# A change to a kernel

A Trainium2 kernel in raw Bass. Each change is traced through the code before it is run; then its result is given, and at the end why.

## The inputs

From the reference program:

~~~python
D_MODEL = 1024
BATCH = 1
SEQ = 256
DEPTH = 1
N_META = 16
BLOCK = 128
PREFIX = BLOCK
N_PAD = PREFIX - N_META
ATT_HEADS = 16
ATT_KV_HEADS = 2
ATT_GROUP = ATT_HEADS // ATT_KV_HEADS
ATT_HEAD_DIM = 64
WINDOW = 128
RET_HEADS = 4
RET_KEY_DIM = 128
RET_VALUE_DIM = 256
ATT_Q_W = ATT_HEADS * ATT_HEAD_DIM
ATT_KV_W = ATT_KV_HEADS * ATT_HEAD_DIM
RET_QK_W = RET_HEADS * RET_KEY_DIM
RET_V_W = RET_HEADS * RET_VALUE_DIM
GATE_W = 2 * D_MODEL
SPLIT_POINTS = (ATT_Q_W,
                ATT_Q_W + ATT_KV_W,
                ATT_Q_W + 2 * ATT_KV_W,
                ATT_Q_W + 2 * ATT_KV_W + RET_QK_W,
                ATT_Q_W + 2 * ATT_KV_W + 2 * RET_QK_W,
                ATT_Q_W + 2 * ATT_KV_W + 2 * RET_QK_W + RET_V_W,
                ATT_Q_W + 2 * ATT_KV_W + 2 * RET_QK_W + 2 * RET_V_W)
IN_WIDTH = ATT_Q_W + 2 * ATT_KV_W + 2 * RET_QK_W + 2 * RET_V_W + GATE_W
N_EXPERTS = 32
TOP_K = 4
D_FF = 1024
SWIGLU_ALPHA = 1.702
SWIGLU_LIMIT = 7.0
EPS = 1e-5
def setup_inputs(seed: int = 0) -> dict:
    key = jax.random.key(seed)
    ks = jax.random.split(key, 20)
    f32 = jnp.float32
    nrm = lambda k, s, sc: jax.random.normal(k, s, f32) * sc
    return {
        "x": nrm(ks[0], (BATCH, SEQ, D_MODEL), 1.0),
        "meta_tokens": nrm(ks[1], (N_META, D_MODEL), 1.0),
        "mix_norm_gain": 1.0 + nrm(ks[2], (DEPTH, D_MODEL), 0.02),
        "w_in": nrm(ks[3], (DEPTH, D_MODEL, IN_WIDTH), D_MODEL ** -0.5),
        "q_norm_gain": 1.0 + nrm(ks[4], (DEPTH, ATT_HEAD_DIM), 0.02),
        "k_norm_gain": 1.0 + nrm(ks[5], (DEPTH, ATT_HEAD_DIM), 0.02),
        "attn_sinks": nrm(ks[6], (DEPTH, ATT_HEADS), 0.5),
        "w_attn_branch": nrm(ks[7], (DEPTH, ATT_Q_W, D_MODEL), ATT_Q_W ** -0.5),
        "w_ret_branch": nrm(ks[8], (DEPTH, RET_V_W, D_MODEL), RET_V_W ** -0.5),
        "w_out": nrm(ks[9], (DEPTH, D_MODEL, D_MODEL), D_MODEL ** -0.5),
        "ffn_norm_gain": 1.0 + nrm(ks[10], (DEPTH, D_MODEL), 0.02),
        "w_router": nrm(ks[11], (DEPTH, D_MODEL, N_EXPERTS), D_MODEL ** -0.5),
        "b_router": nrm(ks[12], (DEPTH, N_EXPERTS), 0.01),
        "w_gate_up": nrm(ks[13], (DEPTH, N_EXPERTS, D_MODEL, 2 * D_FF), D_MODEL ** -0.5),
        "b_gate_up": nrm(ks[14], (DEPTH, N_EXPERTS, 2 * D_FF), 0.01),
        "w_down": nrm(ks[15], (DEPTH, N_EXPERTS, D_FF, D_MODEL), D_FF ** -0.5),
        "b_down": nrm(ks[16], (DEPTH, N_EXPERTS, D_MODEL), 0.01),
    }
def setup_inputs(seed=0):
    import zlib
    import numpy as np
    out = dict(_drawn_inputs(seed))
    spreads = {}
    factors = {'q_norm_gain': 6.981,
     'k_norm_gain': 4.021,
     'b_router': 3.115,
     'b_gate_up': 8.0,
     'b_down': 8.0}
    for name, (base, spread) in spreads.items():
        noise = np.random.default_rng([zlib.crc32(name.encode()), seed]).standard_normal(out[name].shape)
        drawn = base * np.exp(spread * noise) if base else spread * noise
        out[name] = __import__('jax').numpy.asarray(drawn.astype(out[name].dtype))
    for name, factor in factors.items():
        out[name] = (out[name] * factor).astype(out[name].dtype)
    return out
~~~

## The kernel

This version passes the check below. Parts that the changes do not touch are left out, as marked.

~~~python
from contextlib import ExitStack
import numpy as np
import concourse.bass as bass
from concourse import mybir
F32 = mybir.dt.float32
I32 = mybir.dt.int32
U32 = mybir.dt.uint32
ALU = mybir.AluOpType
ACT = mybir.ActivationFunctionType
AX = mybir.AxisListType
P = 128
D = 1024
KC = D // P
META, TOK = 16, 256
ALL = META + TOK
# ... lines 16 to 18 left out
RH, RDK, RDV = 4, 128, 256
EXPERTS, TOPK, FF = 32, 4, 1024
# ... lines 21 to 25 left out
CAP = 64
B1K, B2K = META + BLK, META + 2 * BLK
SCW = B1K + B2K
# ... lines 29 to 35 left out
        for half in range(2):
            kind = ("k", "v")[half] if u == "kv" else u
            n = seen.get(kind, 0)
            table.append((kind, n))
            seen[kind] = n + 1
    return table
CHUNKS = chunk_table()
AT = {c: i for i, c in enumerate(CHUNKS)}
CONST_COLS = {}
# ... lines 45 to 51 stand in the diff
N_CONST = _const_layout()
N_CONST_EARLY = CONST_COLS["tri"][0]
PARAM_COLS = {}
def _param_layout():
    at = 0
    for name, n in (("mix_gain", KC), ("ffn_gain", KC), ("q_gain", 1), ("k_gain", 1), ("sinks", HEADS),
                    ("b_router", EXPERTS), ("w_router", KC * EXPERTS), ("b_gate_up", EXPERTS * 16)):
        PARAM_COLS[name] = (at, n)
        at += n
    return at
N_PARAM = _param_layout()
def constants():
    t = np.zeros((P, N_CONST), np.float64)
    def put(name, a):
        at, n = CONST_COLS[name]
        t[:a.shape[0], at:at + n] = a.reshape(a.shape[0], n)
    p = np.arange(P)
    put("ones", np.ones((P, P)))
    put("ident", np.eye(P))
    put("heads2", (p[:, None] // DH == p[None, :] // DH) * 1.0)
    put("halves", (p[:, None] // DH == np.arange(2)[None]) * 1.0)
    put("eps", np.full((P, 1), EPS))
    put("eps64", np.full((P, 1), DH * EPS))
    slope = 2.0 ** (-8.0 * np.arange(1, HEADS + 1) / HEADS)
    by_pair = np.stack([slope[:PAIRS], slope[PAIRS:]], 1)
# ... lines 77 to 83 stand in the diff
    put("alibi", np.concatenate([-(META + p[:, None] - m), near, -(META + BLK + p[:, None] - m), far, near], 1))
    gamma = 1.0 - 2.0 ** (-5.0 - np.arange(RH))
    q = np.arange(TOK)
    scale = RDK ** -0.5
    d1 = q[None, :] - p[:, None]
    put("decay", np.where(d1[:, None] >= 0, gamma[None, :, None] ** np.maximum(d1, 0)[:, None], 0.0) * scale)
    dm = META + q[None, :] - np.arange(META)[:, None]
    put("decay_meta", gamma[None, :, None] ** dm[:, None] * scale)
    return t.astype(np.float32)
def build(nc, xT, mix_w, consts, params, b_down, w_gate_up, w_down, out):
    with ExitStack() as ctx:
        def sem(name):
            return ctx.enter_context(nc.semaphore(name))
# ... lines 97 to 105 left out
        def cut(reg, at, shape, parts=P):
            n = int(np.prod(shape))
            v = reg[0:parts, at:at + n]
            if len(shape) == 2:
                return v.rearrange("p (a b) -> p a b", b=shape[1])
            if len(shape) == 3:
                return v.rearrange("p (a b c) -> p a b c", b=shape[1], c=shape[2])
            return v
        x_sb = cut(region(KC * ALL), 0, (KC, ALL))
        r_q = region(KC * TOK)
        qT, sig_rg, merged = (cut(r_q, 0, (KC, TOK)) for _ in range(3))
        u2tok = cut(r_q, 0, (2, D))
        at_att = cursor[0]
        r_att = region(KC * ALL)
        xsq, attT = cut(r_att, 0, (KC, ALL)), cut(r_att, 0, (PAIRS, TOK))
        e_gate, e_up = (cut(r_att, 1024 * i, (8, 2 * CAP)) for i in range(2))
        r_rg = region(KC * TOK)
        end_rg = cursor[0]
        rgT = cut(r_rg, 0, (KC, TOK))
        e_sig, e_act = (cut(r_rg, 1024 * i, (8, 2 * CAP)) for i in range(2))
        r_gate = region(4 * TOK)
        gate_sb, e_out = cut(r_gate, 0, (4, TOK)), cut(r_gate, 0, (D,))
        r_rq = region(RH * TOK + RH * ALL)
        rqT, rkT = cut(r_rq, 0, (RH, TOK)), cut(r_rq, RH * TOK, (RH, ALL))
        xeT = cut(r_rq, 0, (KC, 2 * CAP))
        rt = 1024
        logits, chosen, wgt, posm = (cut(r_rq, rt + 64 * i, (2, EXPERTS)) for i in range(4))
        top8 = cut(r_rq, rt + 256, (2, 8))
        top8i = cut(r_rq, rt + 272, (2, 8)).bitcast(U32)
        top8f = cut(r_rq, rt + 288, (2, 8))
# ... lines 136 to 142 stand in the diff
        k_two = cut(r_rv, 0, (ALL,))
        v_kv = cut(r_rv, 2 * ALL, (2, P))
        v_meta = cut(r_rv, 2 * ALL + 2 * P, (P,), META)
        rv_tok, rv_meta = cut(r_rv, 0, (2, D)), cut(r_rv, 2 * D, (D,), META)
        hsq = cut(r_rv, 0, (KC, TOK))
        part_sq, part_logit = (cut(r_rv, KC * TOK + i * TOK, (TOK,)) for i in range(2))
        gu_raw = cut(r_rv, 0, (16, P))
        r_p = region(2 * 2 * SCW + 4 * BLK + 6 * BLK)
        end_p = cursor[0]
        prob = cut(r_p, 0, (2, 2, SCW))
        probT_meta = cut(r_p, 4 * SCW, (4, BLK), META)
        probT = cut(r_p, 4 * SCW + 4 * BLK, (6, BLK))
        sel, selw, selwT = cut(r_p, 0, (2, 2 * CAP)), cut(r_p, 256, (2, 2 * CAP)), cut(r_p, 512, (TOK,))
        rs, rs_meta = cut(r_p, 0, (RH, 3 * BLK)), cut(r_p, RH * 3 * BLK, (RH, TOK), META)
        r_tmp = region(4 * 2 * TOK)
        tmp, sq = (cut(r_tmp, 1024 * i, (2, 2 * TOK)) for i in range(2))
# ... lines 159 to 161 left out
        b_dn = cut(region(D), 0, (D,), EXPERTS)
        at_con = cursor[0]
        con = region(N_CONST)
        r_u = region(KC * ALL)
        u_sb, u2T = cut(r_u, 0, (KC, ALL)), cut(r_u, 0, (KC, TOK))
        small = region(96)
        q_norm, q_rho, q_slope = (cut(small, 32 * i, (2, PAIRS, 2)) for i in range(3))
        v_tok = region(2)
        hit = r_gate[:, 0:2 * TOPK * EXPERTS].rearrange("p (t r e) -> p t r e", t=2, r=TOPK)
        soft = region(40)
        s_max, s_neg, s_sink, s_esink, s_sum, s_den, s_rec = (cut(soft, 4 * i, (2, 2)) for i in range(7))
        def const(name, parts=P):
            at, n = CONST_COLS[name]
            return con[0:parts, at:at + n]
        decay_at = at_con + CONST_COLS["decay"][0]
# ... lines 177 to 181 left out
        ones, ident = const("ones"), const("ident")
        decay = const("decay").rearrange("p (h q) -> p h q", h=RH)
        decay_meta = const("decay_meta", META).rearrange("p (h q) -> p h q", h=RH)
        sinks = param("sinks").rearrange("p (j x) -> p j x", x=2)
        w_rt = param("w_router").rearrange("p (k e) -> p k e", k=KC)
        b_gu = param("b_gate_up").rearrange("p (e c) -> p e c", e=EXPERTS)
        b_gu_quarter = param("b_gate_up").rearrange("p (e c a) -> p a (e c)", e=EXPERTS, a=4)
        slopes = const("slopes").rearrange("p (b j x) -> p b j x", b=2, x=2)
        ps = ctx.enter_context(nc.psum_tensor("ps", [P, 8, 512], F32))
        PROJ, SCORE, PT_META, PT, PV = 0, 2, 4, 5, 7
        COUNT, WT, LOGIT, BIAS = 2, 3, 3, 1
        GATE, UP, DOWN, ADD, Y = 0, 2, 4, 6, 4
        folded, folded_sq = ps[:, COUNT, TOK:TOK + 2 * EXPERTS], ps[:, PROJ, 0:2]
# ... lines 195 to 209 left out
        q_sq, q_stat, q_root, q_ready = sem("q_sq"), sem("q_stat"), sem("q_root"), sem("q_ready")
        scored, score_read, biased = sem("scored"), sem("score_read"), sem("biased")
        exped, prob_ready = sem("exped"), sem("prob_ready")
        turned, turn_read, att_done, att_read = sem("turned"), sem("turn_read"), sem("att_done"), sem("att_read")
        sig_done = sem("sig_done")
        rv_turned, rv_read = sem("rv_turned"), sem("rv_read")
        rscored, rscore_read = sem("rscored"), sem("rscore_read")
        ret_done, ret_sq, ret_stat, ret_root, ret_ready = (sem("ret_done"), sem("ret_sq"), sem("ret_stat"),
                                                          sem("ret_root"), sem("ret_ready"))
# ... lines 219 to 225 stand in the diff
        sel_ready, selw_placed, selw_ready = sem("sel_ready"), sem("selw_placed"), sem("selw_ready")
# ... lines 227 to 232 stand in the diff
        selw_turned, selwT_ready = sem("selw_turned"), sem("selwT_ready")
        summed, stored = sem("summed"), sem("stored")
        vec_step = sem("vec_step")
        def double(d):
            return ring[:, 2 * d:2 * d + 2].rearrange("p a b -> p (a b)")
        def first_place(q):
            if q in (3, 4):
                return spare[q - 3], spare_landed[q - 3], 16
            d = {0: 1, 1: 2, 2: 3, 5: 4, 6: 5, 7: 0}[q]
            return double(d), pair_landed[d], 16
        def place(m, q):
            if isinstance(m, int) and m == 0 and q == 0:
# ... lines 245 to 248 left out
        def _(sp):
# ... lines 250 to 255 left out
            def gate_up_source(lap, q):
                i, x = divmod(q, 2)
                return w_gate_up[bass.ds(2 * lap + x, 1), :, :].rearrange("o (i p j) n -> (o p) i (j n)", i=4, j=2)[:, i]
            def down_source(lap, q):
                g, x = divmod(q, 2)
                return w_down[bass.ds(2 * lap + x, 1), :, :].rearrange("o (g p j) n -> (o p) g (j n)", g=2, j=4)[:, g]
# ... lines 262 to 268 left out
            def first_units():
                for q in range(8):
                    if q < 3:
                        sp.wait_ge(proj_done, 2 * (27 + 2 * q + 1))
                    elif q < 5:
                        sp.wait_ge(proj_read, AT[("wr", KC - 1)] + 1)
# ... lines 275 to 322 left out
        def _(pe):
            mm, turn = nc.tensor.matmul, nc.tensor.transpose
            def project(c):
# ... lines 326 to 333 left out
                if kind == "wr" and i == 0:
                    pe.wait_ge(ret_ready, RH)
                if kind == "out" and i == 0:
                    pe.wait_ge(proj_read, c)
                w = ring[:, unit % SLOTS].rearrange("p (k n) -> p k n", k=KC)
                for k in range(KC):
# ... lines 340 to 349 left out
                    last = mm(ps[:, PROJ + half, 0:rhs.shape[-1]], w[:, k, half * P:(half + 1) * P], rhs,
                              start=(k == 0), stop=(k == KC - 1))
                last.then_inc(proj_done, 1)
            def mix_stats():
                for k in range(KC):
                    if k % 4 == 0:
                        pe.wait_ge(squared, k // 4 + 1)
                    last = mm(ps[:, SCORE, 0:ALL], ones, xsq[:, k], start=(k == 0), stop=(k == KC - 1))
                last.then_inc(mix_stat, 1)
            def mix_stats_by_token():
                for b in range(2):
                    for k in range(KC):
                        last = mm(ps[:, PV, 32 + b:33 + b], xsq[:, k, META + b * BLK:META + (b + 1) * BLK],
                                  ones[:, 0:1], start=(k == 0), stop=(k == KC - 1))
                last.then_inc(mix_stat, 1)
            def q_stats(j):
# ... lines 366 to 368 left out
                for b in range(2):
                    at = b * HEADS + 2 * j
                    last = mm(ps[:, PV, at:at + 2], sq[:, j % 2, b * BLK:(b + 1) * BLK], const("halves"),
                              start=True, stop=True)
                last.then_inc(q_stat, 1)
            def scores(j):
# ... lines 375 to 380 left out
                for x, f in enumerate(heads):
                    mm(ps[:, SCORE + x, 0:B1K], qT[f, j, 0:BLK], k_two[f, 0:B1K], start=True, stop=True)
                for x, f in enumerate(heads):
                    last = mm(ps[:, SCORE + x, B1K:SCW], qT[f, j, BLK:TOK], k_two[f, :], start=True, stop=True)
# ... lines 385 to 396 left out
            def attend(j):
# ... lines 398 to 403 left out
                for b in range(2):
                    for c in range(-1, b + 1):
                        for x in range(2):
                            f = slice(x * DH, (x + 1) * DH)
                            o = ps[f, PV, b * BLK:(b + 1) * BLK]
                            if c < 0:
                                mm(o, v_meta[:, f], probT_meta[:, 2 * b + x], start=True, stop=False)
                            else:
                                last = mm(o, v_kv[:, c, f], probT[:, 3 * x + b + c], start=False, stop=(c == b))
                last.then_inc(att_done, 1)
            def turn_value(i):
                bank = PT_META + i % 2
# ... lines 416 to 419 left out
                turn(ps[0:META, bank, 0:P], t[:, 0:META], ident)
                turn(ps[:, bank, P:2 * P], t[:, META:META + BLK], ident)
                turn(ps[:, bank, 2 * P:3 * P], t[:, META + BLK:ALL], ident).then_inc(rv_turned, 1)
            def ret_scores(h):
# ... lines 424 to 428 left out
                mm(ps[:, SCORE, 0:TOK], rkT[:, h, META:META + BLK], q, start=True, stop=True)
                mm(ps[:, SCORE, TOK:TOK + BLK], rkT[:, h, META + BLK:ALL], q[:, BLK:TOK], start=True, stop=True)
                mm(ps[0:META, SCORE + 1, 0:TOK], rkT[:, h, 0:META], q, start=True, stop=True).then_inc(rscored, 1)
            def ret_bank(h):
                return (SCORE, SCORE + 1, PT + 1, PV)[h]
            def retain(h):
                pe.wait_ge(rscore_read, RH)
                pe.wait_ge(rv_read, 2 * RH)
                bank = ret_bank(h)
                for v in range(2):
                    f = slice((2 * h + v) * P, (2 * h + v + 1) * P)
                    o = ps[:, bank, v * TOK:(v + 1) * TOK]
                    mm(o, rv_meta[:, f], rs_meta[:, h], start=True, stop=False, skip_group_check=True)
                    mm(o, rv_tok[:, 0, f], rs[:, h, 0:TOK], start=False, stop=False, skip_group_check=True)
                    last = mm(o[:, BLK:TOK], rv_tok[:, 1, f], rs[:, h, TOK:TOK + BLK], start=False, stop=True,
                              skip_group_check=True)
                last.then_inc(ret_done, 1)
            def ret_stats(h):
                pe.wait_ge(ret_sq, h + 1)
                bank = PT_META + h % 2
                if h >= 2:
                    pe.wait_ge(ret_root, h - 1)
                for v in range(2):
                    last = mm(ps[:, bank, 0:TOK], ones, sq[:, h % 2, v * TOK:(v + 1) * TOK], start=(v == 0), stop=(v == 1))
# ... lines 453 to 461 left out
            mm(ps[:, PT + 1, 0:ALL], const("heads2"), sq[:, 0, 0:ALL], start=True, stop=True).then_inc(k_stat, 1)
# ... lines 463 to 481 left out
            for h in range(RH):
# ... lines 483 to 489 left out
            turn_value(2 * RH - 1)
# ... lines 491 to 500 left out
            ret_stats(2)
            project(AT[("ga", 5)])
            ret_stats(3)
            for c in range(AT[("ga", 5)] + 1, AT[("out", 0)]):
                project(c)
            def route(g):
                pe.wait_ge(u2_ready, 4 * g + 4)
                for i in range(4):
                    mm(ps[EXPERTS * i:EXPERTS * (i + 1), LOGIT, 0:TOK], w_rt[:, 4 * g + i], u2T[:, 4 * g + i],
# ... lines 510 to 540 stand in the diff
            pe.wait_ge(chosen_ready, 1)
            mm(ps[:, COUNT, 0:EXPERTS], const("tri"), chosen[:, 0], start=True, stop=True)
            mm(ps[:, COUNT, EXPERTS:2 * EXPERTS], ones, chosen[:, 0], start=True, stop=False)
# ... lines 544 to 554 stand in the diff
                dst, arrived, value = where
# ... lines 556 to 565 stand in the diff
                        for b in range(4):
                            at = jj * 2048 + b * 512
                            for x, half in enumerate(halves):
                                last = mm(ps[half, GATE + b], xeT[:, j, half], w[x][:, at:at + 512],
                                          start=(j == 0), stop=(j == 7))
                                if jj == 1 and b == 3:
                                    last.then_inc(gu_used, 1)
            def turn_hidden(n):
                pe.wait_ge(raw_copied, 2 * n + 2)
                for c in range(16):
                    last = turn(ps[:, GATE + c // 4, (c % 4) * P:(c % 4 + 1) * P], gu_raw[:, c], ident)
# ... lines 577 to 583 left out
            def down_step(w, g, j, b, x):
                k = 4 * g + j
                return mm(ps[halves[x], DOWN + b], e_act[:, k, halves[x]], w[:, j * D + b * 512:j * D + (b + 1) * 512],
# ... lines 587 to 596 left out
            def add_back(groups, weights, columns):
                for b in range(4):
                    if not (isinstance(groups, int) and groups + b < 2):
                        pe.wait_ge(added, groups + b - 1)
                    for c in range(2):
                        at = (2 * b + c) * P
                        last = mm(add_ps[:, b % 2, c], weights[:, at:at + P], columns, start=True, stop=True)
                    last.then_inc(summed, 1)
            def first_pair():
                gate_up(0, first_place)
                turn_hidden(0)
                pe.wait_ge(sel_ready, 2)
                pe.wait_ge(gate_read, 1)
                gather()
                pe.wait_ge(bdown_in, 16)
                add_back(0, b_dn, wgtT)
            def pair(m, last_pair):
                gate_up(m + 1, lambda q: place(m, q))
                pe.wait_ge(act_ready, m + 1)
                if not (isinstance(m, int) and m == 0):
                    pe.wait_ge(eout_ready, 2 * m)
                down(0, [landed_unit(place(m, 8 + x)) for x in range(2)])
                turn_hidden(m + 1)
                down(1, [landed_unit(place(m, 10 + x)) for x in range(2)])
                turn_weighted(m)
                if not last_pair:
                    pe.wait_ge(sel_ready, m + 3)
                    pe.wait_ge(gate_read, m + 2)
                    gather()
# ... lines 626 to 639 stand in the diff
            last_m = pe.value_load(last_m_i[0:1, :], min_val=14, max_val=62)
            pair(0, False)
            with pe.Fori(1, last_m) as m:
                pair(m, False)
            pair(last_m, True)
            pe.wait_ge(act_ready, last_m + 2)
            pe.wait_ge(eout_ready, 2 * last_m + 2)
            down(0, [landed_unit(place(last_m + 1, x)) for x in range(2)])
            turn_weighted(last_m + 1)
# ... lines 649 to 660 left out
            for b in range(4):
                pe.wait_ge(eout_ready, 2 * last_m + 3 + b // 2)
                pe.wait_ge(added, 4 * last_m + 7 + b)
                for c in range(2):
                    at = (2 * b + c) * P
                    last = mm(add_ps[:, b % 2, c], e_out[:, at:at + P], selwT, start=True, stop=True)
                last.then_inc(summed, 1)
        @block.scalar
        def _(act):
            A = nc.scalar.activation
# ... lines 671 to 674 left out
            for h in range(2):
                act.wait_ge(x_in[h], 16)
                A(xsq[:, 4 * h:4 * h + 4], x_sb[:, 4 * h:4 * h + 4], ACT.Square).then_inc(squared, 1)
            act.wait_ge(early_in, 16)
            act.wait_ge(mix_stat, 1)
            A(root, ps[:, SCORE, 0:ALL], ACT.Sqrt, bias=const("eps"), scale=1.0 / D).then_inc(mix_root, 1)
            act.wait_ge(params_in, 16)
            act.wait_ge(proj_read, 1)
            A(sq[:, 0, 0:ALL], tmp[:, 0, 0:ALL], ACT.Square).then_inc(k_sq, 1)
            def query(j):
# ... lines 685 to 690 left out
                A(sq[:, j % 2, 0:TOK], ps[:, PROJ + c % 2, 0:TOK], ACT.Square).then_inc(q_sq, 1)
                act.wait_ge(proj_read, c)
                A(qT[:, j], ps[:, PROJ + c % 2, 0:TOK], ACT.Copy, scale=param("q_gain")).then_inc(proj_read, 1)
            act.wait_ge(mix_stat, 2)
            A(v_tok, ps[:, PV, 32:34], ACT.Copy, scale=1.0 / D).then_inc(mix_root, 1)
            query(0)
            act.wait_ge(mix_r, 1)
            A(root, ps[:, PT + 1, 0:ALL], ACT.Sqrt, bias=const("eps"), scale=1.0 / DH).then_inc(k_root, 1)
            act.wait_ge(v_turned, 1)
            A(v_meta, ps[0:META, PT_META, 0:P], ACT.Copy)
            A(v_kv, ps[:, PT, 0:2 * P].rearrange("p (c f) -> p c f", c=2), ACT.Copy).then_inc(v_ready, 1)
# ... lines 702 to 705 left out
            for b in range(2):
                A(q_norm[:, b], ps[:, PV, b * HEADS:(b + 1) * HEADS].rearrange("p (j x) -> p j x", x=2), ACT.Sqrt,
                  bias=v_tok[:, b:b + 1]).then_inc(q_root, 1)
            for i in range(PAIRS + 1):
                if i > 0:
# ... lines 711 to 714 left out
                    A(probT_meta, ps[0:META, PT_META].rearrange("p (a b) -> p a b", b=BLK), ACT.Copy)
                    A(probT.rearrange("p (x c) q -> p x (c q)", x=2), ps[:, PT:PT + 2, 0:3 * BLK],
                      ACT.Copy).then_inc(turn_read, 1)
                if i < PAIRS:
                    act.wait_ge(biased, i + 1)
                    for x in range(2):
                        for b, (lo, hi) in enumerate(((0, B1K), (B1K, SCW))):
                            v = prob[:, i % 2, x, lo:hi]
                            A(v, v, ACT.Exp, bias=s_neg[:, b, x:x + 1], scale=q_rho[:, b, i, x:x + 1],
                              accum_out=s_sum[:, b, x:x + 1])
                    A(s_esink, s_sink, ACT.Exp).then_inc(exped, 1)
                if i > 0:
                    act.wait_ge(att_done, i)
                    A(attT[:, i - 1], ps[:, PV, 0:TOK], ACT.Copy).then_inc(att_read, 1)
            act.wait_ge(proj_read, AT[("ga", 3)] + 1)
            for h in range(RH):
                A(sig_rg[:, 2 * h:2 * h + 2], rgT[:, 2 * h:2 * h + 2], ACT.Sigmoid).then_inc(sig_done, 1)
            A(gate_sb, gate_sb, ACT.Sigmoid).then_inc(gate_sig, 4)
            def value_read(i):
                act.wait_ge(rv_turned, i + 1)
                bank = PT_META + i % 2
                f = slice(i * P, (i + 1) * P)
                A(rv_meta[:, f], ps[0:META, bank, 0:P], ACT.Copy)
                A(rv_tok[:, :, f], ps[:, bank, P:3 * P].rearrange("p (c f) -> p c f", c=2), ACT.Copy).then_inc(rv_read, 1)
            for i in range(2 * RH):
# ... lines 740 to 742 left out
            def ret_square(h):
# ... lines 744 to 746 left out
                A(sq[:, h % 2], ps[:, ret_bank(h)], ACT.Square).then_inc(ret_sq, 1)
            def ret_sqrt(h):
# ... lines 749 to 751 left out
                A(root[:, 0:TOK], ps[:, PT_META + h % 2, 0:TOK], ACT.Sqrt, bias=const("eps"),
# ... lines 753 to 757 left out
            ret_sqrt(1)
            ret_square(3)
            ret_sqrt(2)
            ret_sqrt(3)
            for kind in ("ga", "gr"):
                for i in range(4 if kind == "ga" else 0, KC):
                    act.wait_ge(proj_read, AT[(kind, i)] + 1)
                    A(gate_sb[:, i % 4], gate_sb[:, i % 4], ACT.Sigmoid).then_inc(gate_sig, 1)
            for k in range(KC):
# ... lines 767 to 775 stand in the diff
            act.wait_ge(top_ready, 1)
            for t in range(2):
                A(wgt[:, t], logits[:, t], ACT.Exp, bias=neg_top[:, t:t + 1]).then_inc(route_exp, 1)
            act.wait_ge(h_r, 1)
            for t in range(2):
                act.wait_ge(u2_turned, t + 1)
                A(u2tok[:, t].rearrange("p (i j f) -> p i j f", i=4, j=2),
                  ps[:, Y + 2 * t:Y + 2 * t + 2].rearrange("p b f -> p (b f)").rearrange("p (i f j) -> p i j f", i=4, j=2), ACT.Copy,
                  scale=r_tok[:, t:t + 1]).then_inc(u2tok_ready, 1)
            act.wait_ge(bias_turned, 1)
            A(b_gu.rearrange("p e (c j) -> p e c j", j=4), ps[:, BIAS].rearrange("p (j e c) -> p e c j", j=4, c=4),
              ACT.Copy).then_inc(bias_ready, 1)
            act.wait_ge(wgt_turned, 1)
            A(wgtT, ps[0:EXPERTS, WT, 0:TOK], ACT.Copy).then_inc(wgtT_ready, 1)
            def raw_gate(n):
                act.wait_ge(gu_used, 8 * n + 8)
                A(gu_raw[:, 0:8].rearrange("p (g j) f -> p g j f", g=2),
                  ps[:, GATE:GATE + 2].rearrange("p g (f j) -> p g j f", j=4), ACT.Copy).then_inc(raw_copied, 1)
            def gate_sigmoid(n):
                act.wait_ge(gate_ready, n + 1)
                A(e_sig, e_gate, ACT.Sigmoid, scale=ALPHA).then_inc(sig_ready, 1)
            def down_read(m):
                act.wait_ge(first_half, m + 1)
                A(e_out[:, 0:512], ps[:, DOWN], ACT.Copy).then_inc(eout_ready, 1)
                act.wait_ge(dn_used, 4 * m + 4)
                A(e_out[:, 512:D], ps[:, DOWN + 1], ACT.Copy).then_inc(eout_ready, 1)
            def weights_read(m):
                act.wait_ge(selw_turned, m + 1)
                A(selwT, ps[:, ADD, 0:TOK], ACT.Copy).then_inc(selwT_ready, 1)
# ... lines 805 to 816 left out
        def _(dve):
            V = nc.vector
            steps = [0]
            def link(ins):
                steps[0] += 1
                ins.then_inc(vec_step, 1)
                dve.wait_ge(vec_step, steps[0])
# ... lines 824 to 840 left out
            link(V.reciprocal(root, root))
            V.scalar_tensor_tensor(k_two, tmp[:, 0, 0:ALL], param("k_gain"), root, ALU.mult, ALU.mult).then_inc(k_ready, 1)
            dve.wait_ge(mix_root, 2)
            V.tensor_scalar(v_tok, v_tok, EPS, DH * EPS, ALU.add, ALU.mult).then_inc(mix_r, 1)
# ... lines 845 to 847 left out
            link(V.tensor_tensor(q_slope, q_norm, slopes, ALU.mult))
# ... lines 849 to 851 left out
            def bias_scores(i):
                dve.wait_ge(scored, i + 1)
                for x in range(2):
                    for b, (lo, hi) in enumerate(((0, B1K), (B1K, SCW))):
                        last = V.scalar_tensor_tensor(prob[:, i % 2, x, lo:hi], const("alibi")[:, lo:hi],
                                                      q_slope[:, b, i, x:x + 1], ps[:, SCORE + x, lo:hi],
                                                      ALU.mult, ALU.add)
                last.then_inc(score_read, 1)
                dve.wait_ge(score_read, i + 1)
                V.tensor_reduce(s_max[:, 0], prob[:, i % 2, :, 0:B1K], AX.X, ALU.max)
                link(V.tensor_reduce(s_max[:, 1], prob[:, i % 2, :, B1K:SCW], AX.X, ALU.max))
                link(V.tensor_tensor(s_max, s_max, q_rho[:, :, i], ALU.mult))
                sink = sinks[:, i:i + 1].to_broadcast([P, 2, 2])
                link(V.tensor_tensor(s_max, s_max, sink, ALU.max))
# ... lines 866 to 869 left out
            def normalise(i):
                dve.wait_ge(exped, i + 1)
                link(V.tensor_tensor(s_den, s_sum, s_esink, ALU.add))
                link(V.reciprocal(s_rec, s_den))
                for x in range(2):
                    for b, (lo, hi) in enumerate(((0, B1K), (B1K, SCW))):
# ... lines 876 to 890 left out
            for h in range(RH):
                for v in range(2):
# ... lines 893 to 898 left out
                    if v == 0:
                        dve.wait_ge(rscored, h + 1)
                        V.tensor_tensor(rs[:, h, 0:TOK], ps[:, SCORE, 0:TOK], decay[:, h], ALU.mult)
                        V.tensor_tensor(rs[:, h, TOK:TOK + BLK], ps[:, SCORE, TOK:TOK + BLK], decay[:, h, 0:BLK], ALU.mult)
                        V.tensor_tensor(rs_meta[:, h], ps[0:META, SCORE + 1, 0:TOK], decay_meta[:, h],
                                        ALU.mult).then_inc(rscore_read, 1)
                dve.wait_ge(sig_done, h + 1)
                link(V.tensor_tensor(rgT[:, 2 * h:2 * h + 2], rgT[:, 2 * h:2 * h + 2], sig_rg[:, 2 * h:2 * h + 2], ALU.mult))
            def ret_out(h):
                bank = (SCORE, SCORE + 1, PT + 1, PV)[h]
                dve.wait_ge(ret_root, h + 1)
                rr = tmp[:, 0, 0:TOK]
                link(V.reciprocal(rr, root[:, 0:TOK]))
                g = rgT[:, 2 * h:2 * h + 2]
                link(V.tensor_tensor(g, g, rr.rearrange("p (o t) -> p o t", o=1).to_broadcast([P, 2, TOK]), ALU.mult))
                V.tensor_tensor(g, g, ps[:, bank].rearrange("p (v t) -> p v t", v=2), ALU.mult).then_inc(ret_ready, 1)
            def merge(c):
# ... lines 916 to 924 left out
                elif kind == "wr":
                    dve.wait_ge(gate_sig, KC + i + 1)
                    dve.wait_ge(proj_done, c + 1)
                    gated = tmp[:, (i + 1) % 2, 0:TOK]
                    link(V.tensor_tensor(gated, b, gate_sb[:, i % 4], ALU.mult))
                    V.tensor_tensor(merged[:, i], merged[:, i], gated, ALU.add).then_inc(proj_read, 1)
                elif kind == "out":
                    dve.wait_ge(proj_done, c + 1)
                    h = x_sb[:, i, META:ALL]
                    V.tensor_tensor(h, h, b, ALU.add).then_inc(proj_read, 1)
                    dve.wait_ge(proj_read, c + 1)
                    V.tensor_scalar(u2T[:, i], h, param("ffn_gain")[:, i:i + 1], None, ALU.mult).then_inc(u2_ready, 1)
            for c in range(AT[("wa", 0)], len(CHUNKS)):
                merge(c)
                if c == AT[("wa", 3)]:
                    ret_out(0)
                if c == AT[("ga", 4)]:
                    ret_out(1)
                if c == AT[("ga", 5)]:
# ... lines 944 to 949 stand in the diff
            dve.wait_ge(logit_folded, 1)
            for t in range(2):
                last = V.scalar_tensor_tensor(logits[:, t], folded[:, t * EXPERTS:(t + 1) * EXPERTS], r_tok[:, t:t + 1],
                                              param("b_router"), ALU.mult, ALU.add)
            link(last)
            for t in range(2):
                last = V.max(top8[:, t], logits[:, t])
            link(last)
            V.tensor_scalar(neg_top, top8[:, :, 0], -1.0, None, ALU.mult).then_inc(top_ready, 1)
# ... lines 959 to 966 stand in the diff
            link(V.tensor_tensor(hit[:, :, 0:2], hit[:, :, 0:2], hit[:, :, 2:4], ALU.add))
            V.tensor_tensor(chosen, hit[:, :, 0], hit[:, :, 1], ALU.add).then_inc(chosen_ready, 1)
            dve.wait_ge(chosen_ready, 1)
            dve.wait_ge(route_exp, 2)
            link(V.tensor_tensor(wgt, wgt, chosen, ALU.mult))
            link(V.tensor_reduce(wsum, wgt, AX.X, ALU.add))
# ... lines 973 to 990 stand in the diff
                                place.rearrange("p t (x o) -> p t x o", o=1).to_broadcast([P, 2, 2, CAP]),
                                ALU.is_equal).then_inc(selw_placed, 1)
                dve.wait_ge(selw_placed, m + 1)
                V.tensor_tensor(over, over, w.rearrange("p t (x o) -> p t x o", o=1).to_broadcast([P, 2, 2, CAP]),
                                ALU.mult).then_inc(selw_ready, 1)
            def columns_read(n):
                dve.wait_ge(gathered, n + 1)
                V.tensor_copy(xeT.rearrange("p (b c) s -> p b (c s)", b=2), ps[:, GATE:GATE + 2]).then_inc(xe_ready, 1)
            def hidden(n, lap):
                def link(ins, k):
                    ins.then_inc(vec_step, 1)
                    dve.wait_ge(vec_step, 2 * n + step0 + k)
                def biased(out, bank, half, sem_read, sem_value):
                    for b in range(2):
                        at = 8 * half + 4 * b
                        bias = b_gu[:, bass.ds(2 * lap, 2), at:at + 4].rearrange("p x (k s) -> p k x s", s=1)
                        last = V.tensor_tensor(out[:, 4 * b:4 * b + 4].rearrange("p k (x s) -> p k x s", x=2),
                                               ps[:, bank + b].rearrange("p (k x s) -> p k x s", k=4, x=2),
                                               bias.to_broadcast([P, 4, 2, CAP]), ALU.add)
# ... lines 1010 to 1015 left out
                biased(e_gate, GATE, 0, gate_read, n + 1)
                V.tensor_scalar(e_gate, e_gate, LIMIT, None, ALU.min).then_inc(gate_ready, 1)
                biased(e_up, UP, 1, up_biased, n + 1)
                link(V.tensor_scalar(e_up, e_up, LIMIT, -LIMIT, ALU.min, ALU.max), 1)
                link(V.scalar_tensor_tensor(e_up, e_up, 1.0, e_gate, ALU.add, ALU.mult), 2)
                dve.wait_ge(sig_ready, n + 1)
                if not (isinstance(n, int) and n == 0):
                    dve.wait_ge(dn_used, 4 * n)
                V.tensor_tensor(e_act, e_up, e_sig, ALU.mult).then_inc(act_ready, 1)
            def add_up(groups):
                for b in range(4):
                    dve.wait_ge(summed, groups + b + 1)
                    h = x_sb[:, 2 * b:2 * b + 2, META:ALL]
                    V.tensor_tensor(h, h, add_ps[:, b % 2], ALU.add).then_inc(added, 1)
            def pair(m, last_pair):
                weigh(m, m & 15, (m >> 4) & 3)
                if not last_pair:
                    select((m + 2) & 15, ((m + 2) >> 4) & 3)
                hidden(m + 1, (m + 1) & 15)
                if not last_pair:
                    columns_read(m + 2)
                add_up(4 * m + 4)
            select(0, 0)
# ... lines 1039 to 1052 stand in the diff
            dve.wait_ge(bias_ready, 1)
            select(1, 0)
            hidden(0, 0)
            columns_read(1)
            add_up(0)
            with dve.Fori(0, last_m) as m:
                pair(m, False)
            pair(last_m, True)
            weigh(last_m + 1, 15, ((last_m + 1) >> 4) & 3)
            add_up(4 * last_m + 8)
def _chunk_columns():
    q, kv, rq, rv = HEADS * DH, 2 * DH, RH * RDK, RH * RDV
# ... lines 1065 to 1070 left out
    a = np.arange(DH)
    def columns(kind, i):
        if kind == "q":
            return np.concatenate([i * DH + a, (i + PAIRS) * DH + a])
        return base[kind] + i * P + np.arange(P)
    return columns
def kernel(**inputs):
    import concourse.bacc as bacc
    from concourse.bass_utils import run_bass_kernel_spmd
    a = {k: np.asarray(v) for k, v in inputs.items()}
    h = np.concatenate([a["meta_tokens"], a["x"][0]], 0)
    xT = np.ascontiguousarray(h.T.reshape(KC, P, ALL).transpose(1, 0, 2))
    columns = _chunk_columns()
    w_in = a["w_in"][0]
    rows = np.concatenate([np.concatenate([j * DH + np.arange(DH), (j + PAIRS) * DH + np.arange(DH)])
                           for j in range(PAIRS)])
    full = {"wa": a["w_attn_branch"][0][rows], "wr": a["w_ret_branch"][0], "out": a["w_out"][0]}
    mix_w = np.empty((NU, P, KC, UCOL), np.float32)
    for c, (kind, i) in enumerate(CHUNKS):
        w = full[kind][:, i * P:(i + 1) * P] if kind in full else w_in[:, columns(kind, i)]
        mix_w[c // 2, :, :, (c % 2) * P:(c % 2 + 1) * P] = w.reshape(KC, P, P).transpose(1, 0, 2)
    mix_w = mix_w.reshape(NU, P, KC * UCOL)
    def by_feature(v):
        return v.reshape(KC, P).T
    params = np.concatenate([
        by_feature(a["mix_norm_gain"][0]), by_feature(a["ffn_norm_gain"][0]),
        np.tile(a["q_norm_gain"][0], 2)[:, None], np.tile(a["k_norm_gain"][0], 2)[:, None],
        np.broadcast_to(a["attn_sinks"][0].reshape(2, PAIRS).T.reshape(1, HEADS), (P, HEADS)),
        np.broadcast_to(a["b_router"], (P, EXPERTS)),
        a["w_router"][0].reshape(KC, P, EXPERTS).transpose(1, 0, 2).reshape(P, -1),
        a["b_gate_up"][0].reshape(EXPERTS, 16, P).transpose(2, 0, 1).reshape(P, -1)], 1)
    assert params.shape == (P, N_PARAM)
    arrays = {
        "xT": xT, "mix_w": mix_w, "consts": constants(), "params": np.ascontiguousarray(params),
        "b_down": np.ascontiguousarray(a["b_down"][0]), "w_gate_up": a["w_gate_up"][0], "w_down": a["w_down"][0],
# ... lines 1106 to 1108 left out
    out = nc.dram_tensor("out", (P, KC, TOK), F32, kind="ExternalOutput").ap()
    build(nc, *args, out)
    r = run_bass_kernel_spmd(nc, [{f"in_{k}": v for k, v in arrays.items()}], core_ids=[0])
    y = np.asarray(r.results[0]["out"])
    return np.ascontiguousarray(y.transpose(2, 1, 0)).reshape(1, TOK, D)
~~~

## The check

Each version is built for the chip and then run in the instruction-level simulator with its race detector on. The run must end, and the outputs must be finite and agree with the reference within bounds. A version can fail by a data race, a semaphore race, a deadlock, NaN or inf, wrong values, a read of memory that it has not written, or a refusal by the build. The simulator fills memory that was never written with NaN and refuses most reads of bytes that still belong to an earlier tile.

## Change 1, to the kernel above

~~~diff
--- before.py
+++ after.py
@@ -45,7 +45,7 @@
 def _const_layout():
     at = 0
     for name, n in (("ones", P), ("ident", P), ("heads2", P), ("halves", 2), ("eps", 1), ("eps64", 1), ("slopes", 2 * HEADS), ("fold", EXPERTS),
-                    ("tri", P), ("iota", TOK), ("alibi", SCW), ("decay", RH * TOK), ("decay_meta", RH * TOK)):
+                    ("tri", P), ("from_1", TOK), ("alibi", SCW), ("decay", RH * TOK), ("decay_meta", RH * TOK)):
         CONST_COLS[name] = (at, n)
         at += n
     return at
@@ -77,7 +77,7 @@
     put("slopes", np.broadcast_to(by_pair[None, None], (P, 2, PAIRS, 2)))
     put("fold", (p[:, None] % EXPERTS == np.arange(EXPERTS)[None]) * 1.0)
     put("tri", (p[:, None] < p[None, :]) * 1.0)
-    put("iota", np.broadcast_to(np.arange(TOK)[None], (P, TOK)))
+    put("from_1", np.broadcast_to(np.arange(1, TOK + 1)[None], (P, TOK)))
     near = np.where(p[:, None] >= p[None, :], -(p[:, None] - p[None, :]), MASKED)
     far = np.where(p[None, :] > p[:, None], -(BLK + p[:, None] - p[None, :]), MASKED)
     m = np.arange(META)[None]
@@ -136,7 +136,6 @@
         neg_top, wsum, wrec = (cut(r_rq, rt + 304 + 2 * i, (2,)) for i in range(3))
         n_max, n_over, n_tmp = (cut(r_rq, rt + 310 + i, (1,)) for i in range(3))
         last_m_i = cut(r_rq, rt + 314, (1,)).bitcast(I32)
-        count = cut(r_rq, rt + 316, (EXPERTS,))
         root_tok, r_tok = (cut(r_rq, rt + 348 + 2 * i, (2,)) for i in range(2))
         wgtT = cut(r_rq, rt + 352, (TOK,), EXPERTS)
         r_rv = region(3 * D)
@@ -219,7 +218,8 @@
         gate_sig = sem("gate_sig")
         h_sq, h_root, h_r, u2_ready = sem("h_sq"), sem("h_root"), sem("h_r"), sem("u2_ready")
         u2_turned, u2tok_ready = sem("u2_turned"), sem("u2tok_ready")
-        parts_read, h_folded, logit_folded = sem("parts_read"), sem("h_folded"), sem("logit_folded")
+        parts_read, logit_read = sem("parts_read"), sem("logit_read")
+        h_folded, logit_folded = sem("h_folded"), sem("logit_folded")
         logit_done, top_ready, route_exp = sem("logit_done"), sem("top_ready"), sem("route_exp")
         chosen_ready, counted, pairs_ready = sem("chosen_ready"), sem("counted"), sem("pairs_ready")
         wgt_ready, wgt_turned, wgtT_ready = sem("wgt_ready"), sem("wgt_turned"), sem("wgtT_ready")
@@ -227,6 +227,7 @@
         gu_used, dn_used, first_half = sem("gu_used"), sem("dn_used"), sem("first_half")
         bias_turned, bias_ready, added = sem("bias_turned"), sem("bias_ready"), sem("added")
         gathered, xe_ready = sem("gathered"), sem("xe_ready")
+        half_gathered, half_ready = sem("half_gathered"), sem("half_ready")
         raw_copied, gu_turned, gate_read = sem("raw_copied"), sem("gu_turned"), sem("gate_read")
         up_biased, gate_ready = sem("up_biased"), sem("gate_ready")
         sig_ready, act_ready, eout_ready = sem("sig_ready"), sem("act_ready"), sem("eout_ready")
@@ -510,31 +511,33 @@
                        start=(g == 0), stop=(g == 1), skip_group_check=True)
                 pe.wait_ge(h_sq, 4 * g + 4)
                 for i in range(4):
-                    last = mm(ps[EXPERTS * i:EXPERTS * (i + 1), LOGIT, TOK:2 * TOK], ones[:, 0:EXPERTS], hsq[:, 4 * g + i],
-                              start=False, stop=(g == 1), skip_group_check=True)
+                    last = mm(ps[EXPERTS * i:EXPERTS * (i + 1), COUNT, 0:TOK], ones[:, 0:EXPERTS], hsq[:, 4 * g + i],
+                              start=(g == 0), stop=(g == 1), skip_group_check=True)
                 return last
             for k in range(KC):
                 project(AT[("out", k)])
                 if k == 5:
                     route(0)
             route(1).then_inc(logit_done, 1)
-            for t in range(2):
+            def turn_tokens(t):
                 for k in range(KC):
                     last = turn(ps[:, Y + 2 * t + k // 4, (k % 4) * P:(k % 4 + 1) * P], u2T[:, k, t * P:(t + 1) * P], ident)
                 last.then_inc(u2_turned, 1)
             fold = const("fold")
+            turn_tokens(0)
             pe.wait_ge(parts_read, 1)
             for t in range(2):
                 last = mm(folded_sq[:, t:t + 1], part_sq[:, t * P:(t + 1) * P], fold[:, 0:1],
                           start=True, stop=True)
             last.then_inc(h_folded, 1)
-            pe.wait_ge(parts_read, 2)
+            pe.wait_ge(logit_read, 1)
             for t in range(2):
                 last = mm(folded[:, t * EXPERTS:(t + 1) * EXPERTS], part_logit[:, t * P:(t + 1) * P], fold,
                           start=True, stop=True)
             last.then_inc(logit_folded, 1)
-            for a in range(4):
-                for j in range(4):
+            turn_tokens(1)
+            for j in range(4):
+                for a in range(4):
                     last = mm(ps[EXPERTS * a:EXPERTS * (a + 1), BIAS, j * P:(j + 1) * P],
                               ident.rearrange("p (i j) -> p j i", j=4)[:, j], b_gu_quarter[:, a], start=True, stop=True)
             last.then_inc(bias_turned, 1)
@@ -544,11 +547,14 @@
             mm(ps[:, COUNT, EXPERTS:2 * EXPERTS], const("tri"), chosen[:, 1], start=False, stop=True)
             mm(ps[:, COUNT, 2 * EXPERTS:3 * EXPERTS], ones, chosen[:, 0], start=True, stop=False)
             mm(ps[:, COUNT, 2 * EXPERTS:3 * EXPERTS], ones, chosen[:, 1], start=False, stop=True).then_inc(counted, 1)
+            def gather_rows(bank, k):
+                for t in range(2):
+                    last = mm(ps[:, bank + k // 4, (k % 4) * P:(k % 4 + 1) * P], u2tok[:, t, k * P:(k + 1) * P], sel[:, t],
+                              start=(t == 0), stop=(t == 1))
+                return last
             def gather():
                 for k in range(KC):
-                    o = ps[:, GATE + k // 4, (k % 4) * P:(k % 4 + 1) * P]
-                    for t in range(2):
-                        last = mm(o, u2tok[:, t, k * P:(k + 1) * P], sel[:, t], start=(t == 0), stop=(t == 1))
+                    last = gather_rows(GATE, k)
                 last.then_inc(gathered, 1)
             halves = (slice(0, CAP), slice(CAP, 2 * CAP))
             def landed_unit(where):
@@ -556,10 +562,14 @@
                 pe.wait_ge(arrived, value)
                 return dst
             def gate_up(n, where):
-                pe.wait_ge(xe_ready, n + 1)
-                if not (isinstance(n, int) and n == 0):
+                if isinstance(n, int) and n == 0:
+                    pe.wait_ge(half_ready, 1)
+                else:
+                    pe.wait_ge(xe_ready, n + 1)
                     pe.wait_ge(up_biased, n)
                 for i in range(4):
+                    if i == 2 and isinstance(n, int) and n == 0:
+                        pe.wait_ge(xe_ready, 1)
                     w = [landed_unit(where(2 * i + x)) for x in range(2)]
                     for jj in range(2):
                         j = 2 * i + jj
@@ -626,14 +636,18 @@
                 pe.wait_ge(selwT_ready, m + 1)
                 pe.wait_ge(eout_ready, 2 * m + 2)
                 add_back(4 * m + 4, e_out, selwT)
+            pe.wait_ge(u2tok_ready, 2)
+            pe.wait_ge(sel_ready, 1)
+            for k in range(KC):
+                last = gather_rows(DOWN, k)
+                if k == 3:
+                    last.then_inc(half_gathered, 1)
+            last.then_inc(gathered, 1)
             pe.wait_ge(wgt_ready, 1)
             for t in range(2):
                 last = turn(ps[0:EXPERTS, WT, t * P:(t + 1) * P], wgt[:, t], ident)
             last.then_inc(wgt_turned, 1)
-            pe.wait_ge(u2tok_ready, 2)
-            pe.wait_ge(sel_ready, 1)
             pe.wait_ge(bias_ready, 1)
-            gather()
             pe.wait_ge(wgtT_ready, 1)
             first_pair()
             pe.wait_ge(pairs_ready, 1)
@@ -767,9 +781,7 @@
                 act.wait_ge(proj_read, AT[("out", k)] + 1)
                 A(hsq[:, k], x_sb[:, k, META:ALL], ACT.Square).then_inc(h_sq, 1)
             act.wait_ge(logit_done, 1)
-            A(part_sq, ps[:, LOGIT, TOK:2 * TOK], ACT.Copy).then_inc(parts_read, 1)
-            act.wait_ge(parts_read, 1)
-            A(part_logit, ps[:, LOGIT, 0:TOK], ACT.Copy).then_inc(parts_read, 1)
+            A(part_sq, ps[:, COUNT, 0:TOK], ACT.Copy).then_inc(parts_read, 1)
             act.wait_ge(h_folded, 1)
             A(root_tok, folded_sq, ACT.Sqrt, bias=const("eps"),
               scale=1.0 / D).then_inc(h_root, 1)
@@ -944,6 +956,8 @@
                     ret_out(2)
                 if c == AT[("ga", 5)] + 1:
                     ret_out(3)
+            dve.wait_ge(logit_done, 1)
+            V.tensor_copy(part_logit, ps[:, LOGIT, 0:TOK]).then_inc(logit_read, 1)
             dve.wait_ge(h_root, 1)
             V.reciprocal(r_tok, root_tok).then_inc(h_r, 1)
             dve.wait_ge(h_r, 1)
@@ -959,8 +973,8 @@
             for t in range(2):
                 last = V.max_index(top8i[:, t], top8[:, t], logits[:, t])
             link(last)
-            link(V.tensor_copy(top8f, top8i))
-            i32 = const("iota")[:, 0:EXPERTS].rearrange("p (a b e) -> p a b e", a=1, b=1)
+            link(V.tensor_scalar(top8f, top8i, 1.0, None, ALU.add))
+            i32 = const("from_1")[:, 0:EXPERTS].rearrange("p (a b e) -> p a b e", a=1, b=1)
             link(V.tensor_tensor(hit, i32.to_broadcast([P, 2, TOPK, EXPERTS]),
                                  top8f[:, :, 0:TOPK].rearrange("p t (r o) -> p t r o", o=1).to_broadcast(
                                      [P, 2, TOPK, EXPERTS]), ALU.is_equal))
@@ -973,18 +987,16 @@
             dve.wait_ge(counted, 1)
             pos = ps[:, COUNT, 0:2 * EXPERTS].rearrange("p (t e) -> p t e", t=2)
             link(V.scalar_tensor_tensor(posm, pos, 1.0, chosen, ALU.add, ALU.mult))
-            V.tensor_copy(count, ps[:, COUNT, 2 * EXPERTS:3 * EXPERTS])
-            link(V.tensor_scalar(posm, posm, -1.0, None, ALU.add))
             def select(lap, rnd):
                 place = posm[:, :, bass.ds(2 * lap, 2)]
-                col = const("iota")[:, bass.ds(CAP * rnd, CAP)]
+                col = const("from_1")[:, bass.ds(CAP * rnd, CAP)]
                 V.tensor_tensor(sel.rearrange("p t (x s) -> p t x s", x=2),
                                 col.rearrange("p (a b s) -> p a b s", a=1, b=1).to_broadcast([P, 2, 2, CAP]),
                                 place.rearrange("p t (x o) -> p t x o", o=1).to_broadcast([P, 2, 2, CAP]),
                                 ALU.is_equal).then_inc(sel_ready, 1)
             def weigh(m, lap, rnd):
                 place = posm[:, :, bass.ds(2 * lap, 2)]
-                col = const("iota")[:, bass.ds(CAP * rnd, CAP)]
+                col = const("from_1")[:, bass.ds(CAP * rnd, CAP)]
                 w = wgt[:, :, bass.ds(2 * lap, 2)]
                 over = selw.rearrange("p t (x s) -> p t x s", x=2)
                 V.tensor_tensor(over, col.rearrange("p (a b s) -> p a b s", a=1, b=1).to_broadcast([P, 2, 2, CAP]),
@@ -1039,14 +1051,17 @@
             link(V.reciprocal(wrec, wsum))
             V.tensor_scalar(wgt[:, 0], wgt[:, 0], wrec[:, 0:1], None, ALU.mult)
             V.tensor_scalar(wgt[:, 1], wgt[:, 1], wrec[:, 1:2], None, ALU.mult).then_inc(wgt_ready, 1)
-            link(V.tensor_reduce(n_max, count, AX.X, ALU.max))
+            link(V.tensor_reduce(n_max, ps[:, COUNT, 2 * EXPERTS:3 * EXPERTS], AX.X, ALU.max))
             link(V.tensor_scalar(n_over, n_max, float(CAP), 16.0, ALU.is_gt, ALU.mult))
             for r in (2, 3):
                 link(V.tensor_scalar(n_tmp, n_max, float(r * CAP), 16.0, ALU.is_gt, ALU.mult))
                 link(V.tensor_tensor(n_over, n_over, n_tmp, ALU.add))
             V.tensor_scalar(last_m_i, n_over, 14.0, None, ALU.add).then_inc(pairs_ready, 1)
             step0 = steps[0]
-            columns_read(0)
+            dve.wait_ge(half_gathered, 1)
+            V.tensor_copy(xeT[:, 0:4].rearrange("p c s -> p (c s)"), ps[:, DOWN]).then_inc(half_ready, 1)
+            dve.wait_ge(gathered, 1)
+            V.tensor_copy(xeT[:, 4:8].rearrange("p c s -> p (c s)"), ps[:, DOWN + 1]).then_inc(xe_ready, 1)
             dve.wait_ge(pairs_ready, 1)
             last_m = dve.value_load(last_m_i[0:1, :], min_val=14, max_val=62)
             dve.wait_ge(wgt_ready, 1)
~~~

### Trace

1. Hunks in order.
 - Constant `iota` becomes `from_1`, same width TOK, values 1..256.
 - The SBUF tile `count` goes away.
 - Semaphores `logit_read`, `half_gathered` and `half_ready` are added.
 - `route` puts the squared sums in bank COUNT=2, cols 0:256, instead of bank 3, cols 256:512, with `start=(g == 0)`.
 - The token turns are split around the folds. The bias loops are swapped.
 - `gather_rows(bank, k)` is added. `gate_up(0)` waits `half_ready` first and `xe_ready` at i=2.
 - The first gather goes to DOWN (banks 4, 5), ahead of the `wgt` turns.
 - ACT loses the `part_logit` copy. DVE gains it.
 - `top8f` gets +1, `posm` loses its -1 step, and `n_max` reads PSUM bank 2 directly.
 - `columns_read(0)` becomes two copies.

2. Index arithmetic. Does the offset by one agree everywhere? `top8f` is index+1 in 1..32, compared with `from_1[:, 0:32]` = 1..32, so index 0 hits column 0 and index 31 hits column 31. `posm = (pos + 1) * chosen` gives pos+1 for a chosen token and 0 otherwise. For round 0 the columns are 1..64, so pos 0 goes to slot 0 and pos 63 to slot 63. For round 3 the columns are 193..256, so pos 255 goes to slot 63. An unchosen 0 meets no column. `weigh` uses the same columns. The U32 input of `tensor_scalar` is converted to fp32 as a stream element and the output is fp32, so it is legal and exact.

3. Bank 2 as the new home of the squared sums. Who used it last? It is SCORE and `ret_bank(0)`. `ret_out(0)` reads it and then increments `ret_ready`. `project` of the first "wr" chunk waits `ret_ready` for RH=4, and "out" follows on PE, so the old readers are done before `route(0)` at k=5. Each quadrant i gets `start=True` at g=0 and adds at g=1. The projections of out 6 and 7 write banks 0 and 1 only. Bank 3 holds the logits alone, also started at g=0. On the Trainium skill's PSUM page `first_mm` clears bits per bank and quadrant; here each bank and quadrant has one open group, so none is cut off.

4. Reads after `logit_done`. The increment sits on the last matmul of `route(1)`, and matmuls complete in program order. ACT then reads bank 2 into `part_sq` while DVE reads bank 3 into `part_logit`; PE turns token block 0 into banks 4 and 5. Three disjoint sets. Next, PE waits `parts_read` 1 and writes `folded_sq` in bank 0. Bank 0's last reader was the DVE merge, covered by `u2_ready` 8. PE then waits `logit_read` 1 and writes `folded` in bank 2, cols 256:320. Does ACT still read bank 2? `parts_read` 1 was already met, so no.

5. `part_logit` bytes, r_rv cols 2304:2560. Old content there was `rv_meta`, written by ACT and read by `retain` on PE before `logit_done`. DVE waits `logit_done`, so the overwrite is ordered. The PE reader waits `logit_read`. The removed wait for `parts_read` 2 has no printed counterpart left; the sole remaining increment reaches 1 and only 1 is awaited.

6. Token turns and bias. t=0 uses banks 4, 5 and t=1 uses 6, 7, each with its `u2_turned` increment in order. ACT reads pair t after `u2_turned` t+1, in banks PE no longer writes at that time. The earlier retention banks 6 and 7 were finished through `ret_ready`. The bias loop writes the same 16 disjoint blocks of bank 1, each a closed single-matmul group; with j outside, the order alone differs. A later start in the same quadrant clears bits, not data.

7. Does the direct `n_max` read meet live data? The totals are in bank 2, cols 64:96, finished at `counted`, which DVE awaited earlier. Later PE writes: `gather_rows(DOWN)` in banks 4, 5; `wgt` turns in bank 3; then `gate_up(0)` in banks 0..3, bank 2 included. `gate_up(0)` waits `half_ready` 1. DVE issues that copy after the linked `n_max` reduce, whose `vec_step` wait proves completion. Thus the totals outlive their read. No other engine touches bank 2 meanwhile: ACT is on banks 4 to 7, then 1 and 3.

8. The first gather. PE waits `u2tok_ready` 2, so ACT has left banks 4..7, and `sel_ready` 1. k=0..3 fills bank 4, cols 0, 128, 256, 384; `half_gathered` goes to 1 on k=3's second matmul. k=4..7 fills bank 5 and `gathered` goes to 1. DVE copies bank 4 into `xeT[:, 0:4]` while PE writes bank 5, then bank 5 into `xeT[:, 4:8]`. Shapes are 512 against 512.

9. `gate_up(0)` by hand. i=0 and 1 use j=0..3, covered by `half_ready`; i=2 waits `xe_ready` 1 before j=4. For i=3 the wait has already passed. Banks 0, 1 and 3: `bias_ready` closes bank 1, `wgtT_ready` closes bank 3, and bank 0's ACT read precedes `h_root`, hence `sel_ready`. The next DOWN write by PE is in `pair(0)`, after `xe_ready` 1, so the copies have left banks 4 and 5.

10. Counts afterwards. The `gather()` in `first_pair` raises `gathered` to 2; `columns_read(1)` awaits 2 and raises `xe_ready` to 2; `gate_up(1)` awaits 2. In the middle, m=7: `gate_up(8)` awaits 9, and `columns_read(8)` gave 9. `step0` is taken from `steps[0]` after the removed link, so the later `2 * n + step0 + k` follows the shorter count. `select(1, 0)` overwrites `sel` after DVE awaited `gathered` 1, so the first gather's reads are complete.

11. Could the new order close a cycle? PE's first gather needs `u2tok_ready` (ACT needs `top_ready`, `h_r`, `u2_turned`) and `sel_ready`. DVE produces `top_ready` from `logit_folded`, which PE issues before `turn_tokens(1)`. `select(0, 0)` needs `counted`, which PE issues before the gather. DVE gives `wgt_ready` before waiting `half_gathered`, and the PE gather does not wait on `wgt_ready`. ACT's `wgt_turned` wait comes after its `u2tok` work. Every wait points to an earlier issue.

12. Leftover names. No printed line still uses `iota` or `count`; lines left out could not be checked for them. The new PSUM operands go to DVE only, with fp32 reads and SBUF outputs, each with one PSUM input.

13. Weighing. No fault was found on any traced path. The riskiest new access is `n_max` reading bank 2 shortly before `gate_up(0)` overwrites it, closed by `pe.wait_ge(half_ready, 1)` behind the linked reduce. The forecast is a pass.

Verdict before the run: it passes the check (chance of passing: 92 in 100).

### Result

The version passed the check. It also gave the right result on a Trainium2 chip.

## Why change 1 passed

A near version failed with a data race:

~~~text
PsumBankConflict: PSUM bank conflict (core 0): Activation READ(ps) and the earlier DVE READ(ps) both use PSUM bank 3, partitions 0-31, and nothing orders them: the earlier instruction is DVE instruction #253 and engine Activation is only synchronized with DVE instructions through #252.
Prior Instruction I-3068 : DVE TensorCopy wait:S[logit_done]>=1 out=[dt.float32@arena_set+13888:[[28320, 128], [1, 256]]] in=[dt.float32@ps_set+1536:[[4096, 128], [1, 256]]]  update:S[logit_read]++1
[cut]
~~~

From that version to this one:

~~~diff
--- before.py
+++ after.py
@@ -512,6 +512,6 @@
                 pe.wait_ge(h_sq, 4 * g + 4)
                 for i in range(4):
-                    last = mm(ps[EXPERTS * i:EXPERTS * (i + 1), LOGIT, TOK:2 * TOK], ones[:, 0:EXPERTS], hsq[:, 4 * g + i],
-                              start=False, stop=(g == 1), skip_group_check=True)
+                    last = mm(ps[EXPERTS * i:EXPERTS * (i + 1), COUNT, 0:TOK], ones[:, 0:EXPERTS], hsq[:, 4 * g + i],
+                              start=(g == 0), stop=(g == 1), skip_group_check=True)
                 return last
             for k in range(KC):
@@ -782,5 +782,5 @@
                 A(hsq[:, k], x_sb[:, k, META:ALL], ACT.Square).then_inc(h_sq, 1)
             act.wait_ge(logit_done, 1)
-            A(part_sq, ps[:, LOGIT, TOK:2 * TOK], ACT.Copy).then_inc(parts_read, 1)
+            A(part_sq, ps[:, COUNT, 0:TOK], ACT.Copy).then_inc(parts_read, 1)
             act.wait_ge(h_folded, 1)
             A(root_tok, folded_sq, ACT.Sqrt, bias=const("eps"),
~~~

The likeliest break was the moment after `logit_done`. Both `A(part_sq, ps[:, COUNT, 0:TOK], ACT.Copy)` on Activation and `V.tensor_copy(part_logit, ps[:, LOGIT, 0:TOK])` on DVE wait only for that semaphore, so nothing orders the two reads. The old code ran both copies on Activation, with `act.wait_ge(parts_read, 1)` between them; moving one to DVE removed that order.

What keeps it right is the new place for the squared sums: `ps[EXPERTS * i:EXPERTS * (i + 1), COUNT, 0:TOK]`, bank 2, with the logits alone in bank 3. `start=(g == 0)` gives the sums their own fresh start in that bank.

The near version kept the sums at `LOGIT, TOK:2 * TOK` and read them there. The message names an Activation read and the DVE TensorCopy waiting `S[logit_done]>=1`. Its input `ps_set+1536` is 3 × 512, the first column of bank 3. Disjoint columns did not help.

The rule is in the message and in the Trainium skill's PSUM page: two engines may not access one bank and 32-partition quadrant at once, reads included. That page measured the ScalarE-read with VectorE-read collision on trn2. The near version on a chip: not run.

The trace in hindsight. The forecast was right. Step 4 decided it: the ACT copy in bank 2, the DVE copy in bank 3 and the token turns in banks 4 and 5 are disjoint; step 3 supports it with one open group per bank and quadrant. Step 13 ranked the `n_max` read as riskiest, while the near run showed the two copies after `logit_done` to be a real danger.

Step 12 is false: "The new PSUM operands go to DVE only". ACT also gets one, `ps[:, COUNT, 0:TOK]` for `part_sq`, as step 4 itself uses.

The simulator pass settles the checker's view of the `n_max` read, the split first gather and the semaphore counts. The chip run adds a right result. Step 12 left omitted uses of `iota` and `count` open; the build's success settles those.

To carry over. When one of two PSUM copies moves to another engine and the wait between them goes, check that their sources lie in different banks (or quadrants); disjoint columns of one bank still conflict, even for two reads.
